# Moving one more plain gate block into the attention scope, ahead of the second half of the modulation dot products

A Trainium2 kernel in Tile, reviewed for correctness before it was run.

## The reference

~~~python
import math
import jax, jax.numpy as jnp
from jax import lax
import numpy as np
D_MODEL = 1024
BATCH = 1
SEQ = 1024
DEPTH = 1
CONV_WIDTH = D_MODEL // 2
CONV_KERNEL = 31
N_HEADS = 8
HEAD_DIM = 64
ATT_WIDTH = N_HEADS * HEAD_DIM
N_BRANCH = 2
D_FF = -(-8 * D_MODEL // (3 * 256)) * 256
IN_COLS = 2 * CONV_WIDTH + 3 * ATT_WIDTH + N_BRANCH * D_MODEL
Q_BLOCK = 128
EPS = 1e-6
kernel_name = "hybrid_conformer_stickbreaking_block"
def rmsnorm(x, g):
    xf = x.astype(jnp.float32)
    y = xf * lax.rsqrt(jnp.mean(xf * xf, axis=-1, keepdims=True) + EPS)
    return (y * g.astype(jnp.float32)).astype(x.dtype)
def layernorm(x, g, b):
    xf = x.astype(jnp.float32)
    mu = jnp.mean(xf, axis=-1, keepdims=True)
    xc = xf - mu
    y = xc * lax.rsqrt(jnp.mean(xc * xc, axis=-1, keepdims=True) + EPS)
    return (y * g.astype(jnp.float32) + b.astype(jnp.float32)).astype(x.dtype)
def causal_depthwise_conv(u, w, b):
    ch = u.shape[-1]
    y = lax.conv_general_dilated(
        u, w[:, None, :].astype(u.dtype), window_strides=(1,), padding=[(CONV_KERNEL - 1, 0)],
        dimension_numbers=("NWC", "WIO", "NWC"), feature_group_count=ch)
    return y + b
def stick_breaking_attention(q, k, v):
    s_len = q.shape[1]
    scale = 1.0 / math.sqrt(q.shape[-1])
    qf = q.astype(jnp.float32) * scale
    kf = k.astype(jnp.float32)
    vf = v.astype(jnp.float32)
    outs = []
    for start in range(0, s_len, Q_BLOCK):
        end = start + Q_BLOCK
        z = jnp.einsum("bqhd,bkhd->bhqk", qf[:, start:end], kf[:, :end])
        t_idx = start + jnp.arange(Q_BLOCK)[:, None]
        s_idx = jnp.arange(end)[None, :]
        causal = s_idx < t_idx
        log_keep = jnp.where(causal, jax.nn.log_sigmoid(-z), 0.0)
        log_after = lax.cumsum(log_keep, axis=3, reverse=True) - log_keep
        a = jnp.where(causal, jnp.exp(jax.nn.log_sigmoid(z) + log_after), 0.0)
        outs.append(jnp.einsum("bhqk,bkhd->bqhd", a, vf[:, :end]))
    return jnp.concatenate(outs, axis=1).astype(q.dtype)
def hybrid_mixer(h, w_in, conv_w, conv_b, conv_ln_g, conv_ln_b, w_conv_out, w_att_out, w_o):
    b, s, _ = h.shape
    proj = h @ w_in
    glu_in, qkv, gates = jnp.split(proj, [2 * CONV_WIDTH, 2 * CONV_WIDTH + 3 * ATT_WIDTH], axis=-1)
    u_val, u_gate = jnp.split(glu_in, 2, axis=-1)
    u = u_val * jax.nn.sigmoid(u_gate)
    u = causal_depthwise_conv(u, conv_w, conv_b)
    u = jax.nn.silu(layernorm(u, conv_ln_g, conv_ln_b))
    y_conv = u @ w_conv_out
    qkv = qkv.reshape(b, s, 3, N_HEADS, HEAD_DIM)
    o = stick_breaking_attention(qkv[:, :, 0], qkv[:, :, 1], qkv[:, :, 2])
    y_att = o.reshape(b, s, ATT_WIDTH) @ w_att_out
    g_conv, g_att = jnp.split(gates, 2, axis=-1)
    merged = jax.nn.sigmoid(g_conv) * y_conv + jax.nn.sigmoid(g_att) * y_att
    return merged @ w_o
def swiglu_ffn(h, w_ffn_in, w_ffn_out):
    gate, up = jnp.split(h @ w_ffn_in, 2, axis=-1)
    return (jax.nn.silu(gate) * up) @ w_ffn_out
def _normal(k, shape, scale):
    return jax.random.normal(k, shape, jnp.float32) * scale
def setup_inputs(seed: int = 0) -> dict:
    key = jax.random.key(seed)
    ks = jax.random.split(key, 20)
    D = D_MODEL
    return {
        "x": _normal(ks[0], (BATCH, SEQ, D), 1.0),
        "c": _normal(ks[1], (BATCH, D), 1.0),
        "ada_w": _normal(ks[2], (DEPTH, D, 6 * D), D ** -0.5),
        "ada_b": _normal(ks[3], (DEPTH, 6 * D), 0.02),
        "pre_mix_g": 1.0 + _normal(ks[4], (DEPTH, D), 0.02),
        "post_mix_g": 1.0 + _normal(ks[5], (DEPTH, D), 0.02),
        "pre_ffn_g": 1.0 + _normal(ks[6], (DEPTH, D), 0.02),
        "post_ffn_g": 1.0 + _normal(ks[7], (DEPTH, D), 0.02),
        "w_in": _normal(ks[8], (DEPTH, D, IN_COLS), D ** -0.5),
        "conv_w": _normal(ks[9], (DEPTH, CONV_KERNEL, CONV_WIDTH), CONV_KERNEL ** -0.5),
        "conv_b": _normal(ks[10], (DEPTH, CONV_WIDTH), 0.02),
        "conv_ln_g": 1.0 + _normal(ks[11], (DEPTH, CONV_WIDTH), 0.02),
        "conv_ln_b": _normal(ks[12], (DEPTH, CONV_WIDTH), 0.02),
        "w_conv_out": _normal(ks[13], (DEPTH, CONV_WIDTH, D), CONV_WIDTH ** -0.5),
        "w_att_out": _normal(ks[14], (DEPTH, ATT_WIDTH, D), ATT_WIDTH ** -0.5),
        "w_o": _normal(ks[15], (DEPTH, D, D), D ** -0.5),
        "w_ffn_in": _normal(ks[16], (DEPTH, D, 2 * D_FF), D ** -0.5),
        "w_ffn_out": _normal(ks[17], (DEPTH, D_FF, D), D_FF ** -0.5),
    }
def reference(x, c, ada_w, ada_b, pre_mix_g, post_mix_g, pre_ffn_g, post_ffn_g, w_in, conv_w, conv_b,
              conv_ln_g, conv_ln_b, w_conv_out, w_att_out, w_o, w_ffn_in, w_ffn_out):
    c_act = jax.nn.silu(c)
    for l in range(DEPTH):
        mod = c_act @ ada_w[l] + ada_b[l]
        sh1, sc1, ga1, sh2, sc2, ga2 = [m[:, None, :] for m in jnp.split(mod, 6, axis=-1)]
        h = rmsnorm(x, pre_mix_g[l]) * (1.0 + sc1) + sh1
        y = hybrid_mixer(h, w_in[l], conv_w[l], conv_b[l], conv_ln_g[l], conv_ln_b[l],
                         w_conv_out[l], w_att_out[l], w_o[l])
        x = x + ga1 * rmsnorm(y, post_mix_g[l])
        h = rmsnorm(x, pre_ffn_g[l]) * (1.0 + sc2) + sh2
        y = swiglu_ffn(h, w_ffn_in[l], w_ffn_out[l])
        x = x + ga2 * rmsnorm(y, post_ffn_g[l])
    return x
_drawn_inputs = setup_inputs
def setup_inputs(seed=0):
    import zlib
    import numpy as np
    out = dict(_drawn_inputs(seed))
    spreads = {}
    factors = {'pre_mix_g': 4.644,
     'post_mix_g': 4.761,
     'pre_ffn_g': 4.712,
     'post_ffn_g': 23.298,
     'conv_b': 6.61,
     'conv_ln_g': 25.892,
     'conv_ln_b': 26.178}
    for name, (base, spread) in spreads.items():
        noise = np.random.default_rng([zlib.crc32(name.encode()), seed]).standard_normal(out[name].shape)
        drawn = base * np.exp(spread * noise) if base else spread * noise
        out[name] = __import__('jax').numpy.asarray(drawn.astype(out[name].dtype))
    for name, factor in factors.items():
        out[name] = (out[name] * factor).astype(out[name].dtype)
    return out
~~~

## The kernel before

This version passed the check below.

Parts that the change does not touch are left out, as marked.

~~~python
from collections import deque
from contextlib import ExitStack
from itertools import count
import concourse.bass as bass
import concourse.tile as tile
from concourse import mybir
from concourse._compat import with_exitstack
from concourse.masks import make_identity
F32 = mybir.dt.float32
F32R = mybir.dt.float32r
BF16 = mybir.dt.bfloat16
AF = mybir.ActivationFunctionType
ALU = mybir.AluOpType
PSUM = bass.MemoryType.PSUM
DRAM = bass.MemoryType.DRAM
P = 128
D = 1024
T = 1024
KT = D // P
CH = 512
NCH = T // CH
HD = 64
TAPS = 31
CONVT = 4
PH = 8
CG = P // PH
NG = P // CG
TM = T // PH
SH = (TAPS - 2) // PH + 2
CVT = NG * SH * P // T
FT = 22
EPS = 1e-6
NEG = -1e30
W0_AT = (1, 2, 3)
SH_DVE = (6, 7)
LATER = 100000
NPL = 2
GORDER = (0, 1, 2, 3, 4, 5, 6, 7)
NXT = 7
NWT = 4
Y_POOL = 8
LN_PRI = 100
LN_DVE0 = ()
LN_DVE1 = ()
SILU_POOL = (3,)
LN_AT = 0
T_AT = (1, 1, 2, 2)
SOONER = 5000
A2_PLAIN, A2_PAIR = 5, 3
EARLY = 9
TLATER = 40
CORDER = [(0, 1, 2, 3)] * 6 + [(3, 2, 1, 0)] * 2
FH = FT // 2
NH = KT // 2
GT = 5
LASTJ = 2
AHEAD = 2
FIN_AT = (8, 8)
# ... lines 59 to 62 left out
C_ADAB = 32
C_CB = 80
C_LNG = C_CB + CONVT * NG
C_LNB = C_LNG + CONVT
C_CCOL = C_LNB + CONVT
NVEC = C_CCOL + KT
@with_exitstack
def tile_block(ctx: ExitStack, tc: tile.TileContext, xT, vecs, crow, ada1, ada2, win, wv, wcv, wat, wo, w1, w2, cvw, out):
    nc = tc.nc
    act, dve, pool, pe = nc.scalar, nc.vector, nc.gpsimd, nc.tensor
    def mkpool(stack, name, bufs=1, **kw):
        return stack.enter_context(tc.tile_pool(name=name, bufs=bufs, reuse_waits="tile", **kw))
# ... lines 75 to 77 left out
    dp = ctx.enter_context(tc.tile_pool(name="dp", bufs=1, space=DRAM))
    x1_d = [dp.tile([P, T], F32, name=f"x1_d{k}") for k in range(KT)]
    o_d = [dp.tile([P, T], F32, name=f"o_d{k}") for k in range(4)]
    v_d = [dp.tile([NG, P, TM], F32, name=f"v_d{k}") for k in range(CONVT)]
    u_d = [dp.tile([NG, P, TM], F32, name=f"u_d{k}") for k in range(CONVT)]
    s_d = [dp.tile([P, T], F32, name=f"s_d{n}") for n in range(2 * KT)]
    t_d = [dp.tile([P, 4, 2, CH], F32, name=f"t_d{j}") for j in range(KT // 2)]
    e_d0 = [dp.tile([P, CH], F32, name=f"e_d0_{i}") for i in range(KT)]
    g_d = [dp.tile([P, 2, 2, CH], F32, name=f"g_d{k}") for k in range(FH)]
    w_d = [dp.tile([P, 4, 2, CH], F32, name=f"w_d{k}") for k in range(FH)]
# ... lines 88 to 94 left out
    vec = small.tile([P, NVEC], F32, name="vec")
    with tc.high_priority(offset=3 * SOONER):
        load(vec, vecs)
    ident = small.tile([P, P], F32, name="ident")
    make_identity(nc, ident)
    identb = small.tile([P, P], BF16, name="identb")
    make_identity(nc, identb)
    ones = small.tile([P, P], F32, name="ones")
    pool.memset(ones, 1.0)
    zeros = small.tile([P, P], F32, name="zeros")
    pool.memset(zeros, 0.0)
    mask = small.tile([P, P], BF16, name="mask")
# ... lines 107 to 109 left out
    eps = small.tile([P, 1], F32, name="eps")
    pool.memset(eps, EPS)
    mod = small.tile([P, 48], F32, name="mod")
    scale1 = small.tile([P, KT], F32, name="scale1")
    scale2 = small.tile([P, KT], F32, name="scale2")
    gpost1 = small.tile([P, KT], F32, name="gpost1")
    gpost2 = small.tile([P, KT], F32, name="gpost2")
# ... lines 117 to 140 left out
    def load_w(src, name, hi_eng=act, lo_eng=pool):
        raw = wp.tile([P, T], F32, tag="wraw", name=f"{name}_raw")
        load(raw, src)
        hi = wp.tile([P, T], F32R, tag="whi", name=f"{name}_hi")
        lo = wp.tile([P, T], F32R, tag="wlo", name=f"{name}_lo")
# ... lines 146 to 164 left out
    def bank(name):
        return psm.tile([P, CH], F32, tag="main", name=name)
# ... lines 167 to 170 left out
    with ExitStack() as s0:
        p0 = mkpool(s0, "p0")
        ps0 = mkpool(s0, "ps0", space=PSUM)
        def sq_tile0(name):
            return p0.tile([P, T], F32, tag="sq", name=name, bufs=2)
        cb = sgp.tile([P, D], F32, name="cb", bufs=1)
        aws, xs, w0s = {}, [], []
        with tc.high_priority(offset=2 * SOONER):
            for k in range(KT):
                xk = p0.tile([P, T], F32, name=f"x{k}")
# ... lines 181 to 183 left out
        def load_ada(k):
            aws[k] = p0.tile([P, 2, D], F32, tag="ada_w", name=f"ada_w{k}", bufs=5)
            load(aws[k], ada1[k])
        pvar = [ps0.tile([P, CH], F32, tag="pvar", name=f"pvar{c}", bufs=2) for c in range(NCH)]
        psh = ps0.tile([P, KT], F32, name="psh")
        rstd = p0.tile([P, T], F32, name="rstd0")
        csil = small.tile([P, KT], F32, name="csil")
        sc1 = small.tile([P, KT], F32, name="sc1")
# ... lines 192 to 195 left out
        with tc.high_priority(offset=SOONER):
# ... lines 197 to 211 left out
            warm = small.tile([P, 1], F32, name="warm")
# ... lines 213 to 215 left out
        with tc.high_priority(offset=2 * SOONER):
            for c in range(NCH):
                m, a = (p0.tile([P, CH], F32, tag="nr", name=f"nr{c}{i}", bufs=4) for i in range(2))
                rstd_from(rstd[:, c * CH:(c + 1) * CH], m, a, pvar[c], D)
        q0b = banks2("pq0")
        k0b = {0: bank("pk0_0"), 1: psv.tile([P, CH], F32, tag="av", name="pk0_1")}
        gg0b = {c: ps0.tile([P, CH], F32, tag="pvar", name=f"pgg0_{c}", bufs=2) for c in range(NCH)}
# ... lines 223 to 228 left out
        for k in range(KT):
            with tc.high_priority(offset=SOONER):
# ... lines 231 to 245 left out
                hi, lo = (hp.tile([P, T], F32R, tag="act", name=f"{nm}{k}") for nm in ("hhi", "hlo"))
# ... lines 247 to 253 left out
        for c in range(NCH):
            sg = sgp.tile([P, CH], F32, tag="sg", name=f"sg0_{c}", bufs=2)
# ... lines 256 to 258 left out
    HK = KT // 2
    GPAIRS = GORDER[:KT - NPL]
    PLAIN = [2 * i + q for i in GORDER[KT - NPL:] for q in range(2)]
    B0 = {}
    def w_op(name, src, hi_eng, lo_eng):
        t = wp.tile([P, 2, CH], F32R, tag=("whi", "wlo")[next(uid) % 2], name=name)
# ... lines 265 to 279 left out
    with ExitStack() as sC:
        pc = mkpool(sC, "pc")
        def sg_a(name):
            return sgp.tile([P, CH], F32, tag="sg", name=name, bufs=2)
# ... lines 284 to 290 left out
        with ExitStack() as sA:
# ... lines 292 to 294 left out
            def glu(ct):
                u = pc.tile([P, T], F32, tag="u", name=f"u{ct}", bufs=1)
# ... lines 297 to 302 left out
                for c in range(NCH if ct else 0):
                    sg = sgp.tile([P, CH], F32, tag="sg", name=f"sg{ct}_{c}", bufs=2)
# ... lines 305 to 314 left out
            def conv(ct):
                ph = pc.tile([P, NG, SH - 1 + TM], F32, tag="ph", name=f"ph{ct}", bufs=1)
                pool.memset(ph[:, :, 0:SH - 1], 0.0)
                load(ph[:, :, SH - 1:], v_d[ct].rearrange("g p m -> p g m"))
                wts = []
                for hf in range(2):
                    cv = bank(f"pcv{ct}_{hf}")
                    o = sgp.tile([P, NG // 2, TM], F32, tag="sg", name=f"co{ct}_{hf}", bufs=2)
                    for gi in range(NG // 2):
                        g = hf * (NG // 2) + gi
                        for d in range(SH):
                            n, at = divmod((g * SH + d) * P, T)
                            if n == len(wts):
                                wts.append(wp.tile([P, T], F32, tag="wraw", name=f"cvw{ct}_{n}"))
                                load(wts[n], cvw[ct, n])
                            pe.matmul(cv[:, gi * TM:(gi + 1) * TM], wts[n][:, at:at + P],
                                      ph[:, g, SH - 1 - d:SH - 1 - d + TM], start=(d == 0), stop=(d == SH - 1))
                    for gi in range(NG // 2):
                        b = C_CB + ct * NG + hf * (NG // 2) + gi
                        act.activation(o[:, gi], cv[:, gi * TM:(gi + 1) * TM], AF.Identity, bias=vec[:, b:b + 1],
                                       scale=1.0)
                    load(u_d[ct][hf * (NG // 2):(hf + 1) * (NG // 2)].rearrange("g p m -> p g m"), o)
            def v_half(hf):
                w = [load_w(wv[hf, g], f"wv{hf}_{g}", act, pool if hf else dve) for g in range(2)]
                tiles = []
                for tb in range(KT):
                    if tb % 2 == 0:
                        vslot = pa.tile([P, 2, 4, 2, HD], F32R, tag="vst", name=f"vst{hf}_{tb}", bufs=4)
                    pv = bank(f"pv{hf}_{tb}")
                    tcols = slice(tb * P, (tb + 1) * P)
                    for k in range(KT):
                        whi, wlo = w[k // 4]
                        wc = slice((k % 4) * 256, (k % 4) * 256 + 256)
                        for i, (st, mv) in enumerate(((hhi, whi), (hlo, whi), (hhi, wlo))):
                            pe.matmul(pv[:, :256], st[k][:, tcols], mv[:, wc],
                                      start=(k == 0 and i == 0), stop=(k == KT - 1 and i == 2))
                    vt = vslot[:, tb % 2]
                    pvh = pv[:, :256].rearrange("p (h d) -> p h d", d=HD)
                    act.activation(vt[:, :, 0, :], pvh, AF.Copy)
                    dve.tensor_tensor(vt[:, :, 1, :], pvh, vt[:, :, 0, :], op=ALU.subtract)
                    tiles.append(vt)
                return tiles
            def qk_pair(p):
                qs = [pc.tile([P, T], F32R, tag="qst", name=f"qst{p}_{i}", bufs=3) for i in range(2)]
                ks = [pc.tile([P, T], F32R, tag="kst", name=f"kst{p}_{i}", bufs=3) for i in range(2)]
                kl = [pc.tile([P, T], F32R, tag="klo", name=f"klo{p}_{i}", bufs=3) for i in range(2)]
                A, B = slice(0, HD), slice(HD, P)
                if p == 0:
                    b = q0b
                else:
                    b = banks2(f"pq{p}")
                    gemm(b, load_w(win[8 + p], f"wq{p}"), h, range(KT))
                for c in range(NCH):
                    cs = slice(c * CH, (c + 1) * CH)
                    act.activation(qs[0][A, cs], b[c][A], AF.Copy)
                    act.activation(qs[1][B, cs], b[c][B], AF.Copy)
                    dve.tensor_tensor(qs[0][B, cs], b[c][A], qs[0][A, cs], op=ALU.subtract)
                    dve.tensor_tensor(qs[1][A, cs], b[c][B], qs[1][B, cs], op=ALU.subtract)
                if p == 0:
                    b = k0b
                else:
                    b = banks2(f"pk{p}")
                    gemm(b, load_w(win[12 + p], f"wk{p}"), h, range(KT))
                for c in range(NCH):
                    cs = slice(c * CH, (c + 1) * CH)
                    act.activation(ks[0][A, cs], b[c][A], AF.Copy)
                    act.activation(ks[1][B, cs], b[c][B], AF.Copy)
                    act.activation(ks[0][B, cs], b[c][A], AF.Copy)
                    act.activation(ks[1][A, cs], b[c][B], AF.Copy)
                    for i, src in enumerate((A, B)):
                        for dst in (A, B):
                            dve.tensor_tensor(kl[i][dst, cs], b[c][src], ks[i][src, cs], op=ALU.subtract)
                return qs, ks, kl
            def head(p, hh, qst, kst, klo, vts, oT):
                half = slice(0, HD) if hh == 0 else slice(HD, P)
                other = slice(HD, P) if hh == 0 else slice(0, HD)
                hidx = (2 * p + hh) % 4
                tag = f"{p}_{hh}"
                av = None
                order = CORDER[2 * p + hh]
                for ci, c in enumerate(order):
                    if ci % 2 == 0:
                        av = psv.tile([P, CH], F32, tag="av", name=f"av{tag}_{c}")
                    avc = av[:, (c % 2) * 256:(c % 2) * 256 + 256]
                    kaps = {}
                    nsc = 1 if c < 2 else 2
                    for sc in range(nsc - 1, -1, -1):
                        probs = []
                        for i in (2 * c, 2 * c + 1):
                            W = P * (i + 1)
                            if i not in kaps:
                                kaps[i] = pa.tile([P, T], F32, tag="kap", name=f"ka{tag}_{i}", bufs=2)
                            kap = kaps[i]
                            s_lo, s_hi = sc * CH, min(W, (sc + 1) * CH)
                            w = s_hi - s_lo
                            beta = pa.tile([P, CH], F32, tag="beta", name=f"be{tag}_{i}_{sc}", bufs=4)
                            tcols = slice(i * P, (i + 1) * P)
                            z = psz.tile([P, CH], F32, tag="z", name=f"z{tag}_{i}_{sc}")
                            z_lo = s_lo if w >= 256 else max(0, s_hi - 256)
                            z_hi = max(s_hi, z_lo + 256)
                            zw, zo = z_hi - z_lo, s_lo - z_lo
                            diag = s_hi == W
                            pe.matmul(z[:, :zw], qst[:, tcols], kst[:, z_lo:z_hi], start=True, stop=False)
                            pe.matmul(z[:, :zw], qst[:, tcols], klo[:, z_lo:z_hi], start=False, stop=not diag)
                            if diag:
                                pe.matmul(z[:, zo + w - P:zo + w], identb, mask, start=False, stop=True)
                            act.activation(kap[:, s_lo:s_hi], z[:, zo:zo + w], AF.Sigmoid, bias=0.0, scale=-0.125)
                            act.activation(beta[:, :w], z[:, zo:zo + w], AF.Sigmoid, bias=0.0, scale=0.125)
                            rev = kap[:, s_lo:s_hi][:, ::-1]
                            init = 1.0 if diag else kap[:, s_hi:s_hi + 1]
                            dve.tensor_tensor_scan(rev, rev, rev, init, op0=ALU.mult, op1=ALU.bypass)
                            m = w - 1 if diag else w
                            pool.tensor_tensor(beta[:, :m], beta[:, :m], kap[:, s_lo + 1:s_lo + 1 + m], op=ALU.mult)
                            probs.append(beta)
                        for jp in range(min(c, 2 * sc + 1), 2 * sc - 1, -1):
                            tr = pst.tile([P, CH], F32, tag="tr", name=f"tr{tag}_{c}_{jp}")
                            for jj in range(2):
                                j = 2 * jp + jj
                                for ii in range(2):
                                    jo = (j - 4 * sc) * P
                                    src = zeros if (jp == c and jj == 1 and ii == 0) else probs[ii][:, jo:jo + P]
                                    o = jj * 256 + ii * P
                                    pe.transpose(tr[:, o:o + P], src, ident)
                            ahi = pa.tile([P, CH], F32R, tag="ahi", name=f"ahi{tag}_{c}_{jp}", bufs=2)
                            alo = pa.tile([P, CH], F32R, tag="alo", name=f"alo{tag}_{c}_{jp}", bufs=2)
                            act.activation(ahi, tr, AF.Copy)
                            dve.tensor_tensor(alo, tr, ahi, op=ALU.subtract)
                            for jj in range(2):
                                j = 2 * jp + jj
                                lhs = vts[j][:, hidx].rearrange("p a d -> p (a d)")
                                cols = slice(jj * 256, jj * 256 + 256)
                                pe.matmul(avc, lhs, ahi[:, cols], start=(jp == c and jj == 0), stop=False)
                                pe.matmul(avc, lhs, alo[:, cols], start=False, stop=(jp == 0 and jj == 1))
                    if ci % 2 == 1:
                        cs = slice((c // 2) * CH, (c // 2 + 1) * CH)
                        act.activation(oT[half, cs], av[other], AF.Copy)
                        dve.tensor_tensor(oT[half, cs], av[half], oT[half, cs], op=ALU.add)
            def attend(p, qk, vts):
                qs, ks, kl = qk
                oT = pa.tile([P, T], F32, tag="oT", name=f"oT{p}", bufs=1)
                nxt = None
                for hh in range(2):
                    with tc.high_priority(offset=SOONER):
                        head(p, hh, qs[hh], ks[hh], kl[hh], vts, oT)
                    if hh == 0 and p < 3:
                        nxt = qk_pair(p + 1)
                with tc.high_priority(offset=SOONER):
                    load(o_d[p], oT)
                return nxt
            def t_ops(p):
                for j in range(HK):
                    if T_AT[j] != p:
                        continue
                    f = [wp.tile([P, T], F32, tag="wraw", name=f"f{q}_{j}") for q in range(2)]
                    dve.tensor_tensor(f[0], hhi[j], hlo[j], op=ALU.add)
                    dve.tensor_tensor(f[1], hhi[HK + j], hlo[HK + j], op=ALU.add)
                    b11, b12, b21, b22 = f[0][:, :CH], f[0][:, CH:], f[1][:, :CH], f[1][:, CH:]
                    dve.tensor_tensor(b11, b12, b11, op=ALU.subtract)
                    dve.tensor_tensor(b12, b22, b12, op=ALU.subtract)
                    dve.tensor_tensor(b22, b22, b11, op=ALU.subtract)
                    dve.tensor_tensor(b21, b21, b22, op=ALU.subtract)
                    for q, src in enumerate((b11, b12, b21, b22)):
                        o = wp.tile([P, 2, CH], F32R, tag=("whi", "wlo")[q % 2], name=f"fo{q}_{j}")
                        copy_to(act, o[:, 0], src)
                        dve.tensor_tensor(o[:, 1], src, o[:, 0], op=ALU.subtract)
                        load(t_d[j][:, q], o.bitcast(F32))
            qk = qk_pair(0)
            v = v_half(0)
            for p in range(4):
                glu(p)
                if p == 2:
                    v = v_half(1)
                t_ops(p)
                if p < 3:
                    conv(p)
                qk = attend(p, qk, v)
            conv(3)
            for n in PLAIN[:1]:
                plain(n, bank, sg_a)
        pb = mkpool(sC, "pb")
        psb = mkpool(sC, "psb", 4, space=PSUM)
        a2 = deque(range(2 * KT, 6 * KT))
        def bank_b(name):
            return psb.tile([P, CH], F32, tag="b", name=name)
        def sg_b(name):
            return pb.tile([P, CH], F32, tag="sg", name=name, bufs=6)
        def ada2_dots(n):
            for _ in range(min(n, len(a2))):
                col = a2.popleft()
                w = pb.tile([P, D], F32, tag="aw", name=f"ada2_{col}", bufs=4)
                load(w, ada2[col - 2 * KT])
                dot_c(w, cb, col)
        for n in PLAIN[1:]:
            plain(n, bank_b, sg_b)
            ada2_dots(A2_PLAIN)
        for i in GPAIRS:
            raw = wp.tile([P, T], F32, tag="wraw", name=f"ew{i}")
            load(raw, win[20 + 2 * i])
            e = [sg_b(f"ee{q}_{i}") for q in range(2)]
            k1 = bank_b(f"k1_{i}")
            prod0(k1, w_op(f"a11_{i}", raw[:, :CH], act, pool), "B11")
            act.activation(e[0], k1, AF.Copy)
            load(e_d0[i], e[0])
            k2 = bank_b(f"k2_{i}")
            prod0(k2, w_op(f"a12_{i}", raw[:, CH:], act, pool), "B21")
            dve.tensor_tensor(e[1], k2, e[0], op=ALU.add)
            act.activation(e[1], e[1], AF.Sigmoid, bias=0.0, scale=1.0)
            load(s_d[2 * i][:, :CH], e[1])
            ada2_dots(A2_PAIR)
        add_bias(16, 48)
        fold_gate(gpost1, 16, C_POST1)
        fold_scale(scale2, 32, C_PRE2)
        fold_gate(gpost2, 40, C_POST2)
    sV.close()
    with ExitStack() as sG:
        pg = mkpool(sG, "pg")
        psg = mkpool(sG, "psg", 4, space=PSUM)
        def ot(name, dt=F32):
            return pg.tile([P, 2, CH], dt, tag="op", name=name, bufs=16)
        def xt(name):
            return pg.tile([P, CH], F32, tag="x", name=name, bufs=NXT)
        def st(name):
            return pg.tile([P, CH], F32, tag="s", name=name, bufs=NWT)
        uidg = count()
        def bkg(name):
            if next(uidg) % 7 in (1, 4, 6):
                return bank(name)
            return psg.tile([P, CH], F32, tag="m", name=name)
        def flat(t):
            return t.rearrange("p a b -> p (a b)")
        def make_t(name, src, hi_eng, lo_eng):
            t = ot(name, F32R)
            copy_to(hi_eng, t[:, 0], src)
            lo_eng.tensor_tensor(t[:, 1], src, t[:, 0], op=ALU.subtract)
            return t
        for b, q in (("T2", 3), ("T3", 1), ("T4", 2), ("T1", 0)):
            for j in range(HK):
                t = ot(f"{b}o_{j}", F32R)
                load(t.bitcast(F32), t_d[j][:, q])
                B0[b, j] = t
        pairs, p1s = {}, {}
        def pair_load(i):
            wg = wp.tile([P, T], F32, tag="wraw", name=f"gw{i}a")
            load(wg, win[20 + 2 * i])
            wu = wp.tile([P, T], F32, tag="wraw", name=f"gw{i}b")
            load(wu, win[21 + 2 * i])
            pairs[i] = wg, wu
            p1s[i] = xt(f"ga{i}")
            load(p1s[i], e_d0[i])
        def sig_out(t, n, c):
            act.activation(t, t, AF.Sigmoid, bias=0.0, scale=1.0)
            load(s_d[n][:, c * CH:(c + 1) * CH], t)
        def other_five(i):
            wg, wu = pairs[i]
            p1 = p1s[i]
            a11, a12, a21, a22 = wg[:, :CH], wg[:, CH:], wu[:, :CH], wu[:, CH:]
            s1, s2, s3 = (st(f"g{nm}_{i}") for nm in ("s1", "s2", "s3"))
            v, w_, c21 = xt(f"gv_{i}"), xt(f"gw_{i}"), xt(f"gc_{i}")
            dve.tensor_tensor(s1, a21, a22, op=ALU.add)
            dve.tensor_tensor(s2, s1, a11, op=ALU.subtract)
            s2o = w_op(f"s2o_{i}", s2, act, pool)
            dve.tensor_tensor(s3, a11, a21, op=ALU.subtract)
            s4 = s2
            dve.tensor_tensor(s4, a12, s2, op=ALU.subtract)
            k6 = bkg(f"k6_{i}")
            prod0(k6, s2o, "T2")
            dve.tensor_tensor(v, k6, p1, op=ALU.add)
            k7 = bkg(f"k7_{i}")
            prod0(k7, w_op(f"s3o_{i}", s3, act, pool), "T3")
            dve.tensor_tensor(w_, k7, v, op=ALU.add)
            k4 = bkg(f"k4_{i}")
            prod0(k4, w_op(f"a22_{i}", a22, act, dve), "T4")
            dve.tensor_tensor(c21, k4, w_, op=ALU.add)
            sig_out(c21, 2 * i + 1, 0)
            k5 = bkg(f"k5_{i}")
            prod0(k5, w_op(f"s1o_{i}", s1, act, pool), "T1")
            dve.tensor_tensor(v, k5, v, op=ALU.add)
            dve.tensor_tensor(w_, k5, w_, op=ALU.add)
            k3 = bkg(f"k3_{i}")
            prod0(k3, w_op(f"s4o_{i}", s4, act, dve), "B22")
            dve.tensor_tensor(v, k3, v, op=ALU.add)
            sig_out(v, 2 * i, 1)
            sig_out(w_, 2 * i + 1, 1)
        cacc, chi, clo, yc, wcs = [], [], [], [], {}
        def split_r(src, names, hi_eng, lo_eng):
            hi, lo = (hp.tile([P, T], F32R, tag="act", name=nm) for nm in names)
            copy_to(hi_eng, hi, src)
            lo_eng.tensor_tensor(lo, src, hi, op=ALU.subtract)
            return hi, lo
        def ln_all():
            for ct in range(CONVT):
                t = hp.tile([P, T], F32, tag="act", name=f"cr{ct}")
                load(t, channels(u_d[ct]))
                cacc.append(t)
            for c in range(NCH):
                cs = slice(c * CH, (c + 1) * CH)
                la, lm, ls = (hp.tile([P, 2, CH], F32, tag="act", name=f"l{nm}{c}") for nm in "ams")
                s0_, s1_, mean = la[:, 0], la[:, 1], lm[:, 0]
                e0 = dve if c in LN_DVE0 else pool
                e0.tensor_tensor(s0_, cacc[0][:, cs], cacc[1][:, cs], op=ALU.add)
                for ct in (2, 3):
                    e0.tensor_tensor(s0_, s0_, cacc[ct][:, cs], op=ALU.add)
                pm = psg.tile([P, CH], F32, tag="ln", name=f"lnm{c}", bufs=1)
                pe.matmul(pm, ones, s0_, start=True, stop=True)
                act.activation(mean, pm, AF.Copy, bias=0.0, scale=1.0 / 512)
                for ct in range(CONVT):
                    dve.tensor_tensor(cacc[ct][:, cs], cacc[ct][:, cs], mean, op=ALU.subtract)
                    if ct == 0:
                        act.activation(s1_, cacc[ct][:, cs], AF.Square)
                    else:
                        act.activation(ls[:, ct % 2], cacc[ct][:, cs], AF.Square)
                        (dve if c in LN_DVE1 else pool).tensor_tensor(s1_, s1_, ls[:, ct % 2], op=ALU.add)
                pvv = psg.tile([P, CH], F32, tag="ln", name=f"lnv{c}", bufs=1)
                pe.matmul(pvv, ones, s1_, start=True, stop=True)
                rstd_from(s0_, lm[:, 1], s1_, pvv, 512)
                for ct in range(CONVT):
                    dve.tensor_tensor(cacc[ct][:, cs], cacc[ct][:, cs], s0_, op=ALU.mult)
            for ct in range(CONVT):
                a = cacc[ct]
                g, b_ = vec[:, C_LNG + ct:C_LNG + ct + 1], vec[:, C_LNB + ct:C_LNB + ct + 1]
                dve.tensor_scalar(a, a, g, b_, op0=ALU.mult, op1=ALU.add)
                sg = hp.tile([P, T], F32, tag="act", name=f"csig{ct}")
                act.activation(sg, a, AF.Sigmoid, bias=0.0, scale=1.0)
                o = hp.tile([P, T], F32, tag="act", name=f"csil{ct}")
                ar, sr = (t.rearrange("p (r m) -> p r m", r=PH) for t in (a, sg))
                (pool if ct in SILU_POOL else dve).tensor_tensor(
                    o.rearrange("p (m r) -> p r m", r=PH), ar, sr, op=ALU.mult)
                cacc[ct] = o
        def y_conv(n):
            if n % 2 == 0:
                wcs[n // 2] = load_w(wcv[n // 2], f"wc{n}")
            y = flat(ot(f"yc{n}"))
            load(y, s_d[n])
            yb = {c: bkg(f"pyc{n}_{c}") for c in range(NCH)}
            gemm(yb, wcs[n // 2], (chi, clo), range(4), woff=(n % 2) * CH)
            for c in range(NCH):
                cs = slice(c * CH, (c + 1) * CH)
                dve.tensor_tensor(y[:, cs], yb[c], y[:, cs], op=ALU.mult)
            yc.append(y)
        pair_load(GPAIRS[0])
        for q, i in enumerate(GPAIRS):
            if q + 1 < len(GPAIRS):
                pair_load(GPAIRS[q + 1])
            other_five(i)
            if q == LN_AT:
                with tc.high_priority(offset=LN_PRI):
                    ln_all()
        for ct in range(CONVT):
            hi, lo = split_r(cacc[ct], (f"chi{ct}", f"clo{ct}"), act, dve)
            chi.append(hi)
            clo.append(lo)
        for n in range(KT):
            y_conv(n)
        ohi, olo = [], []
        for p in range(4):
            of = wp.tile([P, T], F32, tag="wraw", name=f"of{p}")
            load(of, o_d[p])
            hi, lo = (flat(ot(f"{nm}{p}", F32R)) for nm in ("ohi", "olo"))
            copy_to(act, hi, of)
            (dve if p % 2 else pool).tensor_tensor(lo, of, hi, op=ALU.subtract)
            ohi.append(hi)
            olo.append(lo)
        wa = None
        for n in range(KT):
            if n % 2 == 0:
                wa = load_w(wat[n // 2], f"wa{n}")
            sg = [xt(f"sga{n}_{c}") for c in range(NCH)]
# ... lines 682 to 696 left out
    def op_tile(name):
        nops[0] += 1
        if nops[0] <= 12:
            return po_.tile([P, 2, CH], F32R, tag="op", name=name, bufs=12)
        return hp.tile([P, 2, CH], F32R, tag="act", name=name)
# ... lines 702 to 706 left out
    HK = KT // 2
    B = {}
    e_d = [dp.tile([P, 2, CH], F32, name=f"e_d{f}") for f in range(EARLY)]
    with ExitStack() as sD:
        pd = mkpool(sD, "pd")
        psd = mkpool(sD, "psd", 7, space=PSUM)
        def sbank(name):
            return psd.tile([P, CH], F32, tag="sum", name=name, bufs=1)
        def rstd_tile(name, ps_sum):
            r = pd.tile([P, CH], F32, tag="rs", name=name, bufs=2)
            m, a = (pd.tile([P, CH], F32, tag="sq", name=f"{name}{i}", bufs=3) for i in "ma")
# ... lines 718 to 720 left out
        def w_o(c):
            ys = []
            acc = pd.tile([P, CH], F32, tag="acc", name=f"ysum{c}", bufs=1)
            for n in range(KT):
                yb = psd.tile([P, CH], F32, tag="main", name=f"pwo{c}_{n}")
                gemm({c: yb}, load_w(wo[n], f"wo{c}_{n}", act, dve), (mhi, mlo), range(KT))
                y = pd.tile([P, CH], F32, tag="y", name=f"y{c}_{n}", bufs=16)
# ... lines 728 to 730 left out
                else:
                    sq = pd.tile([P, CH], F32, tag="sq", name=f"ysq{c}_{n}", bufs=3)
# ... lines 733 to 736 left out
        def mid(c, ys, acc):
# ... lines 738 to 741 left out
            acc2 = pd.tile([P, CH], F32, tag="acc", name=f"xsum{c}", bufs=1) if c == 0 else None
            psx = sbank(f"psx{c}")
            for n in range(KT):
                y = ys[n]
                if n % 2 == 0:
                    xr2 = po_.tile([P, 2, CH], F32, tag="op", name=f"xr{c}_{n}", bufs=12)
# ... lines 748 to 754 left out
                else:
                    sq = pd.tile([P, CH], F32, tag="sq", name=f"xsq{c}_{n}", bufs=3)
# ... lines 757 to 775 left out
        for f in range(EARLY):
            wf = load_w(w1[f], f"we{f}", act, dve)
            e = pd.tile([P, 2, CH], F32, tag="e", name=f"e{f}", bufs=1)
            for i, bn in enumerate(("B11", "B21")):
                kb = psd.tile([P, CH], F32, tag="main", name=f"ke{f}_{i}")
# ... lines 781 to 791 left out
        with tc.high_priority(offset=300):
            for j in range(HK):
                b11, b12, b21, b22 = h2[j, 0], h2[j, 1], h2[HK + j, 0], h2[HK + j, 1]
                t2 = pd.tile([P, CH], F32, tag="sq", name=f"t2_{j}", bufs=3)
# ... lines 796 to 809 left out
    with ExitStack() as sF:
        pf = mkpool(sF, "pf")
        psf = mkpool(sF, "psf", 8, space=PSUM)
        def w_op(name, src, hi_eng, lo_eng):
            t = wp.tile([P, 2, CH], F32R, tag=("whi", "wlo")[next(uid) % 2], name=name)
# ... lines 815 to 825 left out
        def tmp(name):
            return pf.tile([P, CH], F32, tag="t", name=name, bufs=8)
        def wtmp(name):
            return pf.tile([P, CH], F32, tag="wt", name=name, bufs=9)
        def w2_forms(j):
# ... lines 831 to 833 left out
            def put(i, src):
                t = pf.tile([P, 2, CH], F32R, tag="w2o", name=f"w2o_{j}_{i}", bufs=4)
# ... lines 836 to 846 left out
        for f in range(FT):
            wg = wp.tile([P, T], F32, tag="wraw", name=f"w1g{f}")
            load(wg, w1[f])
            wu = wp.tile([P, T], F32, tag="wraw", name=f"w1u{f}")
            load(wu, w1[FT + f])
            a11, a12, a21, a22 = wg[:, :CH], wg[:, CH:], wu[:, :CH], wu[:, CH:]
            def bk(nm):
                return psf.tile([P, CH], F32, tag="main", name=f"{nm}_{f}")
# ... lines 855 to 904 left out
    with ExitStack() as sG:
        pg = mkpool(sG, "pg")
        psg = mkpool(sG, "psg", 4, space=PSUM)
        def g_tile(name):
            return po_.tile([P, 2, CH], F32, tag="op", name=name, bufs=12)
        def h_tile(name, dt=F32):
            return hp.tile([P, 2, CH], dt, tag="act", name=name)
        def x_tile(name):
            return pg.tile([P, 2, CH], F32, tag="xr", name=name, bufs=4)
        def bank(name):
            return psg.tile([P, CH], F32, tag="main", name=name)
        def op2(name, src, hi_eng, lo_eng, t=None):
            if t is None:
                t = pg.tile([P, 2, CH], F32R, tag="gt", name=name, bufs=GT)
# ... lines 919 to 921 left out
        def wop2(name, src, hi_eng, lo_eng):
            t = wp.tile([P, 2, CH], F32R, tag=("whi", "wlo")[next(uid) % 2], name=name)
# ... lines 924 to 926 left out
        ka = [psg.tile([P, CH], F32, tag="ka", name=f"ka_{n}") for n in range(NH)]
# ... lines 928 to 959 left out
        X = [g_tile(f"X{j}") for j in range(FH)]
        Y = [h_tile(f"Y{j}") for j in range(FH)]
        T4 = []
        def w_ready(j, i):
            t = wp.tile([P, 2, CH], F32R, tag=("whi", "wlo")[next(uid) % 2], name=f"w2f{i}_{j}")
            load(t.bitcast(F32), w_d[j][:, i])
            return t[:, 0], t[:, 1]
        def load1(j):
            x = X[j]
            w = wp.tile([P, 2, CH], F32, tag="wraw", name=f"wa_{j}")
# ... lines 970 to 999 left out
        def load4(j):
            w = wp.tile([P, 2, CH], F32, tag="wraw", name=f"wd_{j}")
# ... lines 1002 to 1011 left out
        def sq_tile(name):
            return po_.tile([P, CH], F32, tag="wt", name=name, bufs=3)
        def sum_sq(name, ys):
            acc = pg.tile([P, CH], F32, tag="acc", name=name, bufs=2)
# ... lines 1016 to 1023 left out
        def finish(c, h, ps_sum, yy, last=None):
# ... lines 1025 to 1027 left out
            rs = pg.tile([P, CH], F32, tag="rs", name=f"frs{c}{h}", bufs=2)[:, :n]
# ... lines 1029 to 1050 left out
        c11_d = dp.tile([P, NH, CH], F32, name="c11_d")
# ... lines 1052 to 1073 left out
        W = CH // 2
# ... lines 1075 to 1121 left out
def kernel(**inputs):
# ... lines 1123 to 1165 left out
    for name, arr in host.items():
        arr = np.ascontiguousarray(arr)
        arrays[f"in_{name}_dram"] = arr
        args.append(nc.dram_tensor(f"in_{name}_dram", arr.shape, mybir.dt.from_np(arr.dtype), kind="ExternalInput").ap())
    args.append(nc.dram_tensor("out_0_dram", (KT, P, T), F32, kind="ExternalOutput").ap())
# ... lines 1171 to 1176 left out
~~~

## The change

The gate projection handles the blocks in `PLAIN` directly and the pairs in `GPAIRS` through a Strassen-like product scheme. This version runs two plain blocks instead of one straight after `conv(3)`, while the attention pools are still open. They use the `bank` PSUM tiles and the `sg_a` staging tiles, so TensorE has more work during the tail of attention. The remaining plain blocks still run in the next scope, interleaved with the dot products that build the later modulation columns.

~~~diff
--- before.py
+++ after.py
@@ -488,9 +488,9 @@
                 if p < 3:
                     conv(p)
                 qk = attend(p, qk, v)
             conv(3)
-            for n in PLAIN[:1]:
+            for n in PLAIN[:2]:
                 plain(n, bank, sg_a)
         pb = mkpool(sC, "pb")
         psb = mkpool(sC, "psb", 4, space=PSUM)
         a2 = deque(range(2 * KT, 6 * KT))
@@ -503,9 +503,9 @@
                 col = a2.popleft()
                 w = pb.tile([P, D], F32, tag="aw", name=f"ada2_{col}", bufs=4)
                 load(w, ada2[col - 2 * KT])
                 dot_c(w, cb, col)
-        for n in PLAIN[1:]:
+        for n in PLAIN[2:]:
             plain(n, bank_b, sg_b)
             ada2_dots(A2_PLAIN)
         for i in GPAIRS:
             raw = wp.tile([P, T], F32, tag="wraw", name=f"ew{i}")
~~~

## The check

The check is the build for the chip, then a run in the instruction-level simulator with its race detector on. The run must end, and the outputs must be finite and agree with the reference within bounds. The ways it can end:

A. it passes
B. a data race: two accesses to the same memory (SBUF, PSUM or DRAM) that nothing orders, a PSUM bank conflict among them
C. a semaphore race: a wait that different increments can meet, or an increment or clear that is not ordered with a wait and can change what the wait sees
D. deadlock or hang: instructions wait on each other for ever, whether the build finds the cycle, the simulator stops, or the run times out
E. NaN or inf turns up in an output or on the way
F. wrong values: finite, but they differ from the reference by more than the check allows
G. a read of memory that was never written or still holds another tile's data, or an access out of bounds
H. the build refuses the kernel: no space, an operand or instruction that the hardware rules do not allow, or a check of the builder such as low-precision accumulation
I. the chip stops the program with an error

## The review, before the run

**Work list.** `GORDER[KT - NPL:]` is `(6, 7)`, so `PLAIN` is `[12, 13, 14, 15]`. Before the change, block 12 ran early and 13, 14, 15 ran late. Now 12 and 13 run early and 14, 15 late. Each block still runs exactly once, so every `s_d` row they fill is still produced.

**Early `plain(13, bank, sg_a)`.** It uses the same PSUM tag, the same two-slot `sg` tag and the same weight pool as `plain(12, bank, sg_a)`, which already worked there. No tile shape or `bufs` value changes, so space is unaffected. Tile derives slot release and semaphores from the accesses. The activation operands `hhi`/`hlo` stay live for the later plain blocks and the `prod0` products. No new cyclic wait is visible, and each block should release its slots for the next.

**Late `plain` calls.** `bank_b` and `sg_b` merely see one call fewer. This is safe.

**The side effect in the loop.** The loop over late plain blocks also calls `ada2_dots(A2_PLAIN)`, which is the doubtful place. The queue is `a2 = deque(range(2 * KT, 6 * KT))`, columns 16 to 47, so 32 columns. It is drained only by two calls:
- `ada2_dots(A2_PLAIN)`, 5 columns per late plain block;
- `ada2_dots(A2_PAIR)`, 3 columns per entry of `GPAIRS`, which has 6 entries.

Before: 3 × 5 + 6 × 3 = 33. This covers 32, and `min(n, len(a2))` absorbs the spare one.

After: 2 × 5 + 6 × 3 = 28. Four columns stay in the deque. `popleft` takes them in ascending order, so 16 to 43 are computed and 44, 45, 46, 47 are not.

**Can something else drain it?** `a2` and `ada2_dots` are defined after the early `plain` loop, so `plain` cannot be calling them there. The code between the pair loop and `add_bias(16, 48)` is shown in full, and there is no final `ada2_dots(len(a2))`. Nothing asserts that the deque is empty. The first phase covers only columns 0 to 15, through `ada1`.

**Who reads the missing columns.** `mod` is `small.tile([P, 48], F32, name="mod")`, and no `memset` of it appears in the shown code. `add_bias(16, 48)` works over columns 16 to 47, so it takes 44 to 47 as input with no writer before it. `mod` sits in the long-lived `small` pool, so those bytes should be untouched memory, which the simulator holds as NaN. Tile cannot help: it orders existing writers against readers and cannot invent a missing writer.

**Consequence if the read is let through.** Columns 40 to 47 are the second residual gate, `ga2`. `fold_gate(gpost2, 40, C_POST2)` would make `gpost2[:, 4:8]` NaN. The final residual would then carry NaN in feature blocks 4 to 7, half of the output. `scale2` (columns 32 to 39) and `gpost1` (columns 16 to 23) are complete.

**Alternatives weighed.**
- A zero fill of `mod` in the omitted lines would turn this into finite wrong values, because the gate would be only the bias for half of the features. Nothing suggests such a fill.
- The same fault can be reported as NaN rather than as an uninitialised read, since the fill is NaN. That is the main uncertainty.
- Data race: no unordered pair is introduced; the fault is an absent write.
- Numerics and dtypes: block 13 computes the same product as before, only earlier.
- Build rules: no new operand form.

**Least trust:** the pairing of `for n in PLAIN[2:]` with the fixed quota `A2_PLAIN = 5`. It needs at least 14 columns from the plain loop and now gets 10. Raising `A2_PLAIN` to 7, or draining the deque before `add_bias`, would restore the count.

Chances: A 3%, B 1%, C 1%, D 2%, E 38%, F 4%, G 49%, H 1%, I 1%.

Forecast: G.

## The result

The version read memory that it had not written, or went out of bounds.

~~~text
RuntimeError: Attempt to read data for sbuf tensor mod_159 (id: 13) accessed memory that's partially uninitialized
~~~

## The repair

A later version passed the same check. Against the failing version:

~~~diff
--- before.py
+++ after.py
@@ -40,19 +40,19 @@
 NWT = 4
 Y_POOL = 8
 LN_PRI = 100
 LN_DVE0 = ()
 LN_DVE1 = ()
 SILU_POOL = (3,)
 LN_AT = 0
 T_AT = (1, 1, 2, 2)
 SOONER = 5000
-A2_PLAIN, A2_PAIR = 5, 3
+A2_PLAIN, A2_PAIR = 5, 4
 EARLY = 9
 TLATER = 40
 CORDER = [(0, 1, 2, 3)] * 6 + [(3, 2, 1, 0)] * 2
 FH = FT // 2
 NH = KT // 2
 GT = 5
 LASTJ = 2
 AHEAD = 2
 FIN_AT = (8, 8)
~~~

## Why

The change moves one plain block from the later loop to the earlier one. The later loop does two things per trip: `plain(n, bank_b, sg_b)` and `ada2_dots(A2_PLAIN)`. Removing a trip therefore also removes a request for five modulation columns.

**The supply.** `GORDER` ends in 6, 7 and `NPL` is 2, so `PLAIN` is 12, 13, 14, 15 and `GPAIRS` has the other six entries. The queue `a2 = deque(range(2 * KT, 6 * KT))` holds columns 16 to 47, which is 32 columns. The code shown drains it in two places only.

| Version | Plain trips | Pair trips | Total |
|---|---|---|---|
| Passing | 3 × 5 = 15 | 6 × 3 = 18 | 33 |
| Failing | 2 × 5 = 10 | 6 × 3 = 18 | 28 |
| Repaired | 2 × 5 = 10 | 6 × 4 = 24 | 34 |

The passing version had one column to spare, which `min(n, len(a2))` absorbs. The failing version is four short. Since `popleft()` takes columns in ascending order, 16 to 43 are computed and 44 to 47 stay in the deque.

**The read.** Nothing checks that the deque is empty. After the pair loop comes `add_bias(16, 48)`, whose range includes the four missing columns. `mod` is one `[P, 48]` tile, and in this range the simulator finds columns 16 to 43 written and 44 to 47 not. That matches "accessed memory that's partially uninitialized" on `mod_159`. Tile orders a reader after the writers that exist, and here no writer was ever issued.

**The repair.** The one changed line is `A2_PLAIN, A2_PAIR = 5, 4`, and the increased `A2_PAIR` is the whole cure. Ten columns from the plain trips leave 22. Five pair trips take 20 and the sixth takes the last 2, with `min` capping its request of 4. `A2_PLAIN` stays at 5.

This is a cure and not a silencing of the check: the missing dot products are computed, and no fill of `mod` is added to hide the gap. The repair also keeps `PLAIN[:2]` and `PLAIN[2:]`, so running block 13 early with `bank` and `sg_a` was not at fault.

**What the evidence does not settle.** The message names the tensor but neither the columns nor the instruction. The bodies of `add_bias`, `fold_gate` and `dot_c` are left out. `add_bias(16, 48)` is the first call after the pair loop with a range that covers the gap, and so the likely reader, but the message alone does not prove it. That columns 44 to 47 feed the second half of `gpost2` is read from `fold_gate(gpost2, 40, C_POST2)` and the order of the reference's split.

## On a chip

Yes, it would do harm: no instruction computes columns 44 to 47 of `mod`, so the second residual gate for the last four feature blocks would be built from whatever SBUF held there. This rests on the kernel's code and the reference's split into six parts; nothing shown states what unwritten SBUF holds on a chip or that a chip reports such a read, and it was not run there.

## The review in hindsight

The review was right in cause and letter. The deciding step was to look past the moved `plain` call to the other statement in the same loop body, and then to count: "After: 2 × 5 + 6 × 3 = 28. Four columns stay in the deque." It closed the escape routes by noting that `ada2_dots` is defined after the early loop and that no final drain stands before `add_bias(16, 48)`.

It gave E 38% beside G 49%. That hedge concerned how the simulator would report the fault, and the message settles it: the read itself was refused before a NaN could travel on.

One of its two suggested remedies, `A2_PLAIN` raised to 7, gives 14 + 18 = 32 and would just suffice by count (not run). The repair that passed raised `A2_PAIR` instead, for 34.

## What to carry to other kernels

When a change alters the trip count of a loop, list every statement in the body, because side work drained in fixed portions shrinks along with the main work. Add up portion times trips over all draining loops and compare the sum with the queue's length; here 33 against 32 left room for one column and the change removed five. A cap such as `min(n, len(a2))` absorbs an excess but leaves a shortfall unreported, so look for a final drain or an emptiness check before the first reader. Automatic dependency tracking cannot supply a writer that was never issued.
